# A change to a kernel

A Trainium2 kernel in Tile for eight cores. Each change is traced through the code before it is run; then its result is given, and at the end why.

## The inputs

From the reference program:

~~~python
D_MODEL = 1024
BATCH = 1
SEQ = 1024
DEPTH = 1
DEC_BATCH = 1
DEC_SEQ = 512
PAST_LEN = 128
D_S5 = D_MODEL // 2
S5_GROUP = 16
S5_GROUPS = D_S5 // S5_GROUP
S5_STATE = 64
N_DIR = 2
D_CONV = D_MODEL // 2
CONV_WIDTH = 3
N_MEM = 256
XATTN_HEADS = 4
XATTN_HEAD_DIM = D_MODEL // XATTN_HEADS
D_FF = -(-8 * D_MODEL // (3 * 256)) * 256
N_GATES = 2
D_IN = D_S5 + 3 * D_CONV + N_GATES * D_MODEL
EPS = 1e-6
DT_MIN = 1e-3
DT_MAX = 1e-1
kernel_name = "hybrid_s5_shortconv_memxattn_encoder"
~~~

The reference program's inputs, by name, type and shape, before any split over the cores:

~~~text
x_prompt: bfloat16 [1, 1024, 1024]
x_sample: bfloat16 [1, 512, 1024]
mem_prompt: bfloat16 [1, 256, 1024]
mem_sample: bfloat16 [1, 256, 1024]
norm_mix_g: bfloat16 [1, 1024]
w_in: bfloat16 [1, 1024, 4096]
b_gate: bfloat16 [1, 2048]
s5_a_re: bfloat16 [1, 2, 32, 64]
s5_a_im: bfloat16 [1, 2, 32, 64]
s5_log_dt: bfloat16 [1, 2, 32]
s5_b_re: bfloat16 [1, 2, 32, 64, 16]
s5_b_im: bfloat16 [1, 2, 32, 64, 16]
s5_c_re: bfloat16 [1, 2, 32, 16, 64]
s5_c_im: bfloat16 [1, 2, 32, 16, 64]
s5_d: bfloat16 [1, 512]
w_glu_a: bfloat16 [1, 512, 1024]
w_glu_b: bfloat16 [1, 512, 1024]
conv_w: bfloat16 [1, 3, 512]
w_conv_out: bfloat16 [1, 512, 1024]
w_o: bfloat16 [1, 1024, 1024]
norm_xattn_g: bfloat16 [1, 1024]
norm_mem_g: bfloat16 [1, 1024]
w_q: bfloat16 [1, 1024, 1024]
w_kv: bfloat16 [1, 1024, 2048]
w_xo: bfloat16 [1, 1024, 1024]
norm_ffn_g: bfloat16 [1, 1024]
w_gate_up: bfloat16 [1, 1024, 5632]
w_down: bfloat16 [1, 2816, 1024]
norm_final_g: bfloat16 [1024]
~~~

## The kernel

This version passes the check below. Parts that the changes do not touch are left out, as marked.

~~~python
import math
import ml_dtypes
import numpy as np
import concourse.bass as bass
from concourse import mybir
from concourse.libnrt import PhysicalAddress, get_dma_mask_from_physical, logical_to_physical_core_id
ALL = ("core_a", "core_b", "hbm")
F32 = mybir.dt.float32
BF16 = mybir.dt.bfloat16
FP16 = mybir.dt.float16
AF = mybir.ActivationFunctionType
ALU = mybir.AluOpType
EPS = 1e-6
GROUPS = [list(range(8))]
MAGIC = 12582912.0
TWO_PI = 6.283185
# ... lines 17 to 27 left out
def _consts():
    ident = np.eye(128, dtype=np.float32)
    eg = np.zeros((128, 4, 240), np.float32)
# ... lines 31 to 39 left out
    ones = np.ones((128, 128), np.float32)
    cb = np.concatenate([4.0 * ident, eg.reshape(128, -1), sel, ones], axis=1)
    kk = np.zeros((8, 18), np.float32)
# ... lines 43 to 47 left out
        kk[dg, 17] = 1
    kph = np.concatenate([np.arange(128), np.arange(64), np.arange(64), np.arange(128)]).astype(np.float32)
    m0 = (np.arange(128) < 64).astype(np.float32)
    cols = np.stack([m0, 1 - m0, -m0, m0 - 1, TWO_PI * (2 * m0 - 1), np.full(128, EPS)], 1)
    cf = np.concatenate([np.tile(kk.reshape(1, -1), (128, 1)), np.tile(kph[None], (128, 1)), cols], axis=1)
    hm = np.ones((8, 4), np.float32)
    hm[0, 0] = hm[0, 2] = 0
    hm[7, 1] = hm[7, 3] = 0
    return ident.astype(ml_dtypes.bfloat16), cb.astype(ml_dtypes.bfloat16), cf.astype(np.float32), hm
def kernel(tc, ins, outs):
    nc = tc.nc
    from contextlib import ExitStack
    with ExitStack() as st:
        st.enter_context(nc.allow_non_contiguous_dma(reason="small parameter loads"))
        st.enter_context(nc.allow_low_precision(reason="bf16 activations"))
        cst = st.enter_context(tc.tile_pool(name="cst", bufs=1))
        act = st.enter_context(tc.tile_pool(name="act", bufs=1))
        tmp = st.enter_context(tc.tile_pool(name="tmp", bufs=2))
        wring = st.enter_context(tc.tile_pool(name="wring", bufs=7))
        psp = st.enter_context(tc.tile_pool(name="psp", bufs=8, space=bass.MemoryType.PSUM))
        def psum(dt=F32):
            return psp.tile([128, 512] if dt == F32 else [128, 1024], dt, tag="ps", name="ps")
        rot = st.enter_context(tc.tile_pool(name="rot", bufs=5))
        class View:
            def __init__(self, ap):
                self.ap = ap
            def __getitem__(self, key):
                return self.ap[key]
        def shared(tag, shape, dt, cap):
            t = act.tile([128, cap], dt, tag=tag, name=tag)
            names = "abc"[: len(shape)]
            n = int(np.prod(shape))
            pat = f"p ({' '.join(names)}) -> p {' '.join(names)}"
            return View(t[:, 0:n].rearrange(pat, **dict(zip(names, shape))))
        def ring3(dt=BF16):
            t = rot.tile([128, 8, 192], BF16, tag="r3", name="r3")
            return t if dt == BF16 else View(t[:].bitcast(dt))
        V, S, G, P = nc.vector, nc.scalar, nc.gpsimd, nc.tensor
        pid = nc.sync.partition_id()
        idd = nc.inline_tensor(_consts()[0], name="id_const")
        cb_np, cf_np, hm_np = _consts()[1:]
        cbd = nc.inline_tensor(cb_np, name="cb_const")
        cfd = nc.inline_tensor(cf_np, name="cf_const")
        hmd = nc.inline_tensor(hm_np, name="hm_const")
        identt = cst.tile([128, 128], BF16, name="identt")
        cb = cst.tile([128, cb_np.shape[1]], BF16, name="cb")
        cf = cst.tile([128, cf_np.shape[1]], F32, name="cf")
        hm = cst.tile([4, 1], F32, name="hm")
        xt1 = act.tile([128, 1024], BF16, name="xt1")
        xt2 = act.tile([64, 1024], BF16, name="xt2")
        xt3 = act.tile([128, 1024], BF16, tag="xf0", name="xf0")
        prg = cst.tile([128, 128], BF16, name="prg")
        prm = cst.tile([128, 128], BF16, name="prm")
        ldc = cst.tile([128, 1], BF16, name="ldc")
# ... lines 102 to 104 left out
        warm = cst.tile([128, 512], BF16, name="warm")
        V.memset(warm[:], 0.0)
        nhalf = cst.tile([128, 4], F32, name="nhalf")
        ss12 = cst.tile([128, 2], F32, name="ss12")
        rr12 = cst.tile([128, 2], F32, name="rr12")
        V.memset(ss12[:], 1.0)
        V.memset(nhalf[:], -0.5)
        ur = act.tile([128, 8, 192], BF16, tag="ur", name="ur")
        ycr = act.tile([128, 8, 512], BF16, tag="ycr", name="ycr")
        U = act.tile([128, 4, 256], BF16, name="U")
        GCS = shared("gh", [8, 2, 256], BF16, 4224)
        bblk = act.tile([128, 8, 240], BF16, name="bblk")
        qT = act.tile([128, 8, 192], BF16, tag="qT", name="qT")
        w_in = ins["w_in"][0].rearrange("(k p) m -> p k m", p=128)
        def wblock(src_ap, shape, after=None):
            n = int(np.prod(shape))
            assert n <= 4096
            t = wring.tile([128, 4096], BF16, tag="w", name="w")
            if after is not None:
                V.tensor_copy(t[0:1, 0:1], after)
            v = t[:, 0:n]
            v = v.rearrange("p (a b) -> p a b", a=shape[0])
            nc.sync.dma_start(out=v, in_=src_ap)
# ... lines 128 to 198 stand in the diff
            def norm_T(xt, rows, dst, g, rr=None, mask=None, act_half=False, on_act=False):
                if rr is None:
                    ss = tmp.tile([128, 1], F32, tag="ss", name="ss")
                    square_sum(xt, rows, ss[0:rows])
                    rt = tmp.tile([128, 1], F32, tag="rr", name="rr")
                    rr = rt[0:rows, 0:1]
                    rsq(rr, ss[0:rows])
                if mask is not None:
                    V.tensor_tensor(rr[0:4], rr[0:4], mask, ALU.mult)
                dg_ = tmp.tile([128, 128], FP16, tag="dg_", name="dg_")
                if on_act:
                    S.mul(dg_[0:rows], ident[0:rows], rr)
                else:
                    V.tensor_scalar(dg_[0:rows], ident[0:rows], rr, None, ALU.mult)
                n = dst.shape[2]
                for q in range(2):
                    pt = psum()
                    for k in range(4):
                        P.matmul(pt[:, k * 128 : k * 128 + n], lhsT=xt[:, (q * 4 + k) * 128 : (q * 4 + k) * 128 + 128], rhs=dg_[0:rows, 0:n], start=True, stop=True)
                    pv = pt[:].rearrange("p (k t) -> p k t", k=4)[:, :, 0:n]
                    if g is None:
                        S.copy(dst[:, q * 4 : q * 4 + 4], pv)
                        continue
                    gs = g[:, q * 4 : q * 4 + 4]
                    if act_half and q == 1:
                        for k in range(4):
                            S.activation(dst[:, q * 4 + k], pv[:, k], AF.Copy, scale=gs[:, k : k + 1])
                    else:
                        V.tensor_tensor(dst[:, q * 4 : q * 4 + 4], pv, gs.unsqueeze(2).to_broadcast([128, 4, n]), ALU.mult)
            gcol = cst.tile([128, 5, 8], F32, name="gcol")
            pc = psum(BF16)
            P.transpose(pc[:, 0:8], prg[0:8, :], ident[0:8, 0:8])
            pw_ = psum()
            for i in range(3):
                P.matmul(pw_[:], lhsT=warm[:, 0:128], rhs=warm[:], start=True, stop=True)
            V.tensor_copy(gcol[:, 0, :], pc[:, 0:8])
# ... lines 235 to 240 stand in the diff
            usb = act.tile([128, 4, 192], BF16, name="usb")
            wu4 = w_u.rearrange("p k (c t) -> p k t c", t=4)
            for tp in range(2):
                ps = psum()
                for i in range(2):
                    t = tp * 2 + i
                    for k in range(8):
                        P.matmul(ps[:, i * 192 : i * 192 + 192], lhsT=wu4[:, k, t], rhs=xT[:, k, 0:192], start=(k == 0), stop=(k == 7))
                v = ps[:, 0:384].rearrange("p (t c) -> p t c", t=2)
                for i in range(2):
                    o = usb[:, tp * 2 + i].rearrange("p (s c) -> p c s", s=8)
                    V.tensor_copy(o[:, 0:16, :], v[:, i, 0:128].rearrange("p (c s) -> p c s", s=8))
                    V.tensor_copy(o[:, 16:24, :], v[:, i, 128:192].rearrange("p (c s) -> p c s", s=8))
            with tc.collective(replica_groups=GROUPS, shared_outs=[ur[0:64]], sems=1, stream="s5") as cc:
                inc = cc.remote_dma_broadcast_einops(
# ... lines 256 to 271 stand in the diff
            cT = act.tile([128, 2, 8, 16], F32, name="cT")
            V.tensor_copy(cT[:], pc[:, 0:256].rearrange("p (i d c) -> p i d c", i=2, d=8))
            bg, cw, dcol = pcol[:, 0:16], pcol[:, 16:28].rearrange("p (i k) -> p k i", i=3), pcol[:, 28:32]
            def small(name, n=8, dt=F32):
                return act.tile([128, n], dt, name=name)
            are, aim, ldt = s5c[:, 0:8], s5c[:, 8:16], s5c[:, 32:40]
            dt_, rho, tau, tr = small("dt_"), small("rho"), small("tau"), small("tr")
            S.activation(dt_[:], ldt, AF.Exp)
# ... lines 280 to 282 left out
            def frac(x, scratch):
                V.tensor_scalar(scratch, x, MAGIC, -MAGIC, ALU.add, ALU.add)
                V.tensor_tensor(x, x, scratch, ALU.subtract)
            frac(tau[:], tr[:])
# ... lines 287 to 289 left out
            V.tensor_tensor(EX, kk, rho[:].unsqueeze(2).to_broadcast([128, 8, 18]), ALU.mult)
            S.activation(EX, EX, AF.Exp)
            r8 = small("r8")
            S.activation(r8[:], rho[:], AF.Exp, scale=8.0)
            V.tensor_tensor(AN, kk, tau[:].unsqueeze(2).to_broadcast([128, 8, 18]), ALU.mult)
            frac(AN, tsc[:])
# ... lines 296 to 320 stand in the diff
            G.tensor_copy(D0[:], r8[:].unsqueeze(2).to_broadcast([128, 8, 192]))
            G.memset(D0[:, :, 0:1], 0.0)
            G.memset(D0[:, 0:4, 128:129], 0.0)
            G.memset(D0[:, 4:8, 64:65], 0.0)
            nr, den, fr, fi, q1, al, be, nal = (small(f"s_{i}") for i in range(8))
            c17, s17 = CS[:, :, 17], SN[:, :, 17]
            V.tensor_scalar(nr[:], c17, -1.0, None, ALU.add)
            V.tensor_tensor(den[:], are, are, ALU.mult)
            V.tensor_tensor(q1[:], aim, aim, ALU.mult)
            V.tensor_tensor(den[:], den[:], q1[:], ALU.add)
# ... lines 331 to 354 left out
            WST = act.tile([128, 8, 8, 16], BF16, name="WST")
            scb = act.tile([128, 8192], FP16, tag="kva", name="kva")
            scf = scb[:].bitcast(F32)
            w4a, w4b = (scf[:, i * 1152 : i * 1152 + 1024].rearrange("p (a b c) -> p a b c", a=8, b=8) for i in range(2))
            def bc_k(x, n):
                return x.unsqueeze(3).to_broadcast([128, 8, n, 16])
            def bc_p(x, n):
                return x.unsqueeze(2).to_broadcast([128, 8, n, 16])
# ... lines 363 to 370 stand in the diff
            V.scalar_tensor_tensor(UV[:, 0], C0, M0, UV[:, 4], ALU.mult, ALU.add)
            V.tensor_scalar(UV[:, 4], C0, NM1, None, ALU.mult)
            V.scalar_tensor_tensor(UV[:, 1], S0, NM0, UV[:, 4], ALU.mult, ALU.add)
            V.tensor_scalar(UV[:, 4], S0, NM0, None, ALU.mult)
# ... lines 375 to 388 stand in the diff
            def gates(blk, m0, tps=(0, 1)):
                for tp in tps:
                    ps = psum()
                    for i in range(2):
                        mm(ps[:, i * 192 : i * 192 + 192], blk, tp * 2 + i, xT[:, :, 0:192])
                    for i in range(2):
# ... lines 395 to 462 stand in the diff
                P.transpose(pw[:, dg * 128 : dg * 128 + 128], WST[:, dg].rearrange("p s c -> p (s c)"), ident)
# ... lines 464 to 470 stand in the diff
                for g in range(4):
                    dg = d * 4 + g
                    ps = psum()
                    for i in range(2):
                        lh = WS[:, dg, i * 64 : i * 64 + 128]
                        rhs = U[:, g, 0:192] if d == 0 else U[:, g, 191::-1]
                        P.matmul(ps[:, i * 192 : i * 192 + 192], lhsT=lh, rhs=rhs, start=True, stop=True)
                    ab = tmp.tile([128, 2, 192], BF16, tag="ab", name="ab")
                    V.tensor_tensor(ab[:], ps[:, 0:384].rearrange("p (i c) -> p i c", i=2), CSI[:, dg], ALU.mult)
                    V.tensor_tensor(srot[:, dg], ab[:, 0], ab[:, 1], ALU.add)
            for d in range(2):
                V.tensor_tensor_scan(
                    gst[:, d * 4 : d * 4 + 4].rearrange("p g c -> p (g c)"),
                    D0[:, d * 4 : d * 4 + 4].rearrange("p g c -> p (g c)"),
                    srot[:, d * 4 : d * 4 + 4].rearrange("p g c -> p (g c)"),
                    0.0, ALU.mult, ALU.add,
                )
                for g in range(4):
# ... lines 489 to 495 stand in the diff
                for i in (1, 2):
# ... lines 497 to 502 stand in the diff
                n = 0
                for s in range(8):
                    cf_ = CA[:, g].rearrange("p k c -> p (k c)")
                    P.matmul(
                        pm[:, g * 128 + s * 16 : g * 128 + 128], lhsT=bblk[:, g, (7 - s) * 16 : (7 - s) * 16 + 128], rhs=cf_[:, 0 : (8 - s) * 16],
# ... lines 508 to 510 left out
                for s in range(8):
                    cb_ = CA[:, 4 + g].rearrange("p k c -> p (k c)")
                    P.matmul(
                        pm[:, g * 128 : g * 128 + (s + 1) * 16], lhsT=bblk[:, 4 + g, (7 - s) * 16 : (7 - s) * 16 + 128], rhs=cb_[:, (8 - s) * 16 : 144],
                        start=False, stop=(s == 7), skip_group_check=True,
                    )
# ... lines 517 to 535 stand in the diff
                for g in range(4):
                    o = ps[:, g * 128 : g * 128 + 128]
                    P.matmul(o, lhsT=U[:, g, b * 128 : b * 128 + 128], rhs=Mi[:, g], start=True, stop=False)
                    for i, tab in ((0, CA), (1, CB)):
                        P.matmul(o, lhsT=GCS[:, g, i, b * 128 : b * 128 + 128], rhs=tab[:, g, 1:9].rearrange("p k c -> p (k c)"), start=False, stop=False)
                    for i, tab in ((0, CA), (1, CB)):
                        lh = GCS[:, 4 + g, i, b * 128 : b * 128 + 128]
                        P.matmul(o, lhsT=lh, rhs=tab[:, 4 + g, 0:8].rearrange("p k c -> p (k c)"), start=False, stop=(i == 1))
                y = act.tile([128, 512], BF16, name=nm)
                n = 128 if b == 0 else 64
                S.activation(
                    y[0:n].rearrange("q (g p s) -> q g s p", s=8, g=4),
                    ps[0:n].rearrange("q (g s p) -> q g s p", g=4, s=8),
                    AF.Gelu_apprx_tanh,
                )
                yout.append(y)
            with tc.collective(replica_groups=GROUPS, shared_outs=[ycr[:]], sems=1, stream="s5") as cc:
# ... lines 553 to 583 stand in the diff
                ps = psum()
                for fi_ in range(2):
                    ft = fp * 2 + fi_
                    for s in range(8):
                        P.matmul(
                            ps[:, fi_ * 192 + s * 24 : fi_ * 192 + s * 24 + 24],
                            lhsT=ycv[:, ft * 128 : ft * 128 + 128, s], rhs=sel24, start=True, stop=True,
                        )
                v = ps[:, 0:384].rearrange("p (f s c) -> p f c s", f=2, s=8)
                for o, c0, c1 in ((0, 0, 16), (128, 16, 24)):
                    n = (c1 - c0) * 8
# ... lines 595 to 600 stand in the diff
            pss = {}
            def steps(ps, tile, a, b):
                lo, hi, ops = tile
                for q in range(a, min(b, len(ops))):
                    w = ops[q][1].shape[-1]
                    o0 = ops[q][2] if len(ops[q]) > 2 else 0
                    P.matmul(ps[:, lo + o0 : lo + o0 + w], lhsT=ops[q][0], rhs=ops[q][1], start=(q == 0), stop=(q == len(ops) - 1), skip_group_check=True)
# ... lines 608 to 631 left out
        def dense(ws, rhs, m):
            blk, c = ws[m // 4], (m % 4) * 128
            return [(blk[:, k, c : c + 128], rhs[:, k]) for k in range(8)]
        def two(ps, n=192):
            return ps[:, 0 : 2 * n].rearrange("p (t c) -> p t c", t=2)
        with tc.manual_schedule(engines=ET_PE):
            wga = wblock(ins["w_glu_a"][0].rearrange("(k p) m -> p k m", p=128), (4, 1024))
            wgb = wblock(ins["w_glu_b"][0].rearrange("(k p) m -> p k m", p=128), (4, 1024))
            mg = ring3(FP16)
            def glu_evac(m):
                def f(ps):
# ... lines 643 to 645 left out
                    V.scalar_tensor_tensor(t1[:], tb[:], 1.0, ps[:, 0:192], ALU.add, ALU.mult)
                    V.scalar_tensor_tensor(t1[:], tg[:, m], 1.0, t1[:], ALU.add, ALU.mult)
                    V.tensor_tensor(mg[:, m], t1[:], cg[:, m], ALU.add)
                return f
            run(
                [
                    (
                        [(lo, lo + 192, [(w_[:, k, m * 128 : m * 128 + 128], yT[:, k]) for k in range(4)]) for lo, w_ in ((192, wgb), (0, wga))],
                        glu_evac(m),
                    )
                    for m in range(8)
# ... lines 657 to 663 stand in the diff
            sq = ring3()
            def wo_tile(i, m):
                ops = dense(wo, mg, m)
                ops.append((xt1[:, m * 128 : m * 128 + 128], ident4))
                ops.append((xt2[:, m * 128 : m * 128 + 128], ident4[0:64, 0:64], 128))
                return (i * 192, i * 192 + 192, ops[0:1] + ops[8:] + ops[1:8])
            def wo_evac(tp):
                def f(ps):
                    v = two(ps)
                    sl = slice(tp * 2, tp * 2 + 2)
                    V.tensor_tensor(hg[:, sl], v, gq[:, sl].unsqueeze(2).to_broadcast([128, 2, 192]), ALU.mult)
# ... lines 675 to 694 left out
            def scores(h):
# ... lines 696 to 707 left out
                for b in range(2):
                    S.activation(
                        pb_[:, b], sc[:, b * 256 : b * 256 + 256], AF.Exp,
                        bias=mx[:, b : b + 1], scale=ra[:, b : b + 1], accum_out=sm[:, b : b + 1],
# ... lines 712 to 806 left out
            for q in range(11):
                t = wring.tile([128, 4096], BF16, tag="w", name="w")
                blk = t[:].rearrange("p (k two m) -> p k two m", k=8, two=2)
# ... lines 810 to 830 left out
        def to_rank0(fo, n, gas, stream):
            bufs = [g_ for g_, _ in gas]
            with tc.collective(replica_groups=GROUPS, shared_outs=bufs, sems=1, stream=stream) as cc:
                for arm in tc.SwitchCoreId([mybir.EngineType.Pool], n=256):
# ... lines 835 to 837 left out
                    if rank == 0:
                        cc.wait_entry_barrier(synchronizes=bufs)
                        inc = sum(bin(get_dma_mask_from_physical(core(k), core(0))).count("1") for k in range(1, 8))
                        cc.wait_inc(cc.sems[0], inc * len(gas), acquire=bufs)
                    else:
                        to = PhysicalAddress.from_phys(core(0), node_id=arm.node_id_4)
                        for g_, sl in gas:
                            cc.remote_dma(
                                g_[:, rank, :], fo[0:n, sl], remote_sem=cc.sems[0], pid=to.pnc, routing_id=to.rid,
                                dma_engine_mask=get_dma_mask_from_physical(core(rank), core(0)),
                            )
        gb0 = act.tile([128, 8192], FP16, tag="kva", name="kva")
        gb1 = act.tile([128, 8, 512], BF16, tag="ycr", name="ycr")
# ... lines 851 to 922 left out
        with tc.manual_schedule(engines=ET_PE):
            finish(2)
        send(2)
~~~

## The check

Each version is built for the chip and then run in the instruction-level simulator with its race detector on. The run must end, and the outputs must be finite and agree with the reference within bounds. A version can fail by a data race, a semaphore race, a deadlock, NaN or inf, wrong values, a read of memory that it has not written, or a refusal by the build. The simulator fills memory that was never written with NaN and refuses most reads of bytes that still belong to an earlier tile. Tile gives a tile its slot at its first write; tiles of one tag take their slots in the order in which the code first writes them, while other ready work may be reordered; a deadlock over slots is found when the kernel is built. The race detector takes semaphore waits and drains, with what follows from them, as order. Queue order serves between TensorE's matmuls and transposes, except in the row-tile case below; on another engine it does not order a compute instruction's write after an earlier compute instruction's read, whatever the distance. It also counts as data races, when nothing orders them, two engines on one PSUM bank and 32-partition quadrant, reads included; two matmuls from different row tiles of one tiling mode into one bank and quadrant; and two Pool instructions in which different Q7 cores both read or both write the same 16 partitions, the cores being counted from each operand's start partition. A wait on an engine's compute instruction covers its earlier compute instructions. Most reads of SBUF or PSUM bytes last written under another tensor's name are refused, padding included.

## Change 1, to the kernel above

~~~diff
--- before.py
+++ after.py
@@ -128,71 +128,70 @@
             return v
         brw = cst.tile([128, 2, 8, 16], BF16, name="brw")
         crw = cst.tile([128, 2, 2, 64], BF16, name="crw")
-        for i, nm in enumerate(["s5_a_re", "s5_a_im"]):
-            nc.scalar.dma_start(
-                out=prm[i * 8 : i * 8 + 8, :].rearrange("r (h n) -> r h n", h=2),
-                in_=ins[nm][0].rearrange("d g n -> (d g) n").unsqueeze(1).to_broadcast([8, 2, 64]),
-            )
-        G.dma_start(out=ldc[32:40, :], in_=ins["s5_log_dt"][0].rearrange("d (g o) -> (d g) o", o=1))
-        G.dma_start(out=prm[40:56, :], in_=ins["b_gate"][0].rearrange("(k p) -> k p", p=128))
-        G.dma_start(out=prm[56:68, :], in_=ins["conv_w"][0].rearrange("i (k p) -> (i k) p", p=128))
-        G.dma_start(
-            out=prm[68:72, :].rearrange("g (s p) -> g s p", s=8),
-            in_=ins["s5_d"][0].rearrange("(g p) -> g p", p=16).unsqueeze(1).to_broadcast([4, 8, 16]),
-        )
-        for i, nm in enumerate(["s5_c_re", "s5_c_im"]):
-            G.dma_start(
-                out=crw[:, i],
-                in_=ins[nm][0].rearrange("d g p n -> (d g p) n").unsqueeze(1).to_broadcast([128, 2, 64]),
-            )
+        E = mybir.EngineType
+        def rsq(out, ss, n=1024):
+            V.tensor_scalar(out, ss, 1.0 / n, EPS, ALU.mult, ALU.add)
+            G.tensor_tensor(out, out, nhalf[0 : out.shape[0], 0 : out.shape[1]], ALU.pow)
         xp, xs = ins["x_prompt"][0], ins["x_sample"][0]
         nc.sync.dma_start(out=xt1[:], in_=xp[bass.ds(pid * 128, 128), :])
         nc.sync.dma_start(out=xt2[:], in_=xs[bass.ds(pid * 64, 64), :])
-        sq1 = tmp.tile([128, 1024], BF16, tag="sqj", name="sqj", bufs=1)
-        S.activation(sq1[:], xt1[:], AF.Square, accum_out=ss12[:, 0:1])
-        V.scalar_tensor_tensor(U[0:64].rearrange("p a b -> p (a b)"), xt2[:], 1.0, xt2[:], ALU.mult, ALU.mult, accum_out=ss12[0:64, 1:2])
-        V.tensor_scalar(rr12[:], ss12[:], 1.0 / 1024, EPS, ALU.mult, ALU.add)
-        G.tensor_tensor(rr12[:], rr12[:], nhalf[:, 0:2], ALU.pow)
-        for i, nm in enumerate(["s5_b_re", "s5_b_im"]):
-            for h in range(2):
-                G.dma_start(out=brw[h * 64 : h * 64 + 64, i], in_=ins[nm][0].rearrange("d g n p -> n (d g) p"))
-        for i, nm in enumerate(["norm_xattn_g", "norm_mem_g", "norm_ffn_g", "norm_final_g"]):
-            src = ins[nm] if nm == "norm_final_g" else ins[nm][0]
-            G.dma_start(out=prg[8 + i * 8 : 16 + i * 8, :], in_=src.rearrange("(k p) -> k p", p=128))
-        nc.scalar.dma_start(out=identt[:], in_=idd[:, :])
-        nc.scalar.dma_start(out=prg[0:8, :], in_=ins["norm_mix_g"][0].rearrange("(k p) -> k p", p=128))
+        for i, (src, row) in enumerate([(xp, (pid * 128 + 1023) % 1024), (xp, (pid * 128 + 128) % 1024), (xs, (pid * 64 + 511) % 512), (xs, (pid * 64 + 64) % 512)]):
+            nc.sync.dma_start(out=xt3[i : i + 1, :], in_=src[bass.ds(row, 1), :])
+        nc.sync.dma_start(out=hm[:], in_=hmd[bass.ds(pid, 1), :].rearrange("a p -> p a"))
         wub = wring.tile([128, 4096], BF16, tag="w", name="w")
         w_u = wub[:].rearrange("p (a b) -> p a b", a=8)
         for i in range(2):
             nc.sync.dma_start(out=w_u[:, i * 4 : i * 4 + 4], in_=w_in[:, i * 4 : i * 4 + 4, 0:512])
         nc.sync.dma_start(out=cf[:], in_=cfd[:, :])
-        nc.sync.dma_start(out=xt3[0:1, :], in_=xp[bass.ds((pid * 128 + 1023) % 1024, 1), :])
-        nc.sync.dma_start(out=xt3[1:2, :], in_=xp[bass.ds((pid * 128 + 128) % 1024, 1), :])
-        nc.sync.dma_start(out=xt3[2:3, :], in_=xs[bass.ds((pid * 64 + 511) % 512, 1), :])
-        nc.sync.dma_start(out=xt3[3:4, :], in_=xs[bass.ds((pid * 64 + 64) % 512, 1), :])
-        nc.sync.dma_start(out=hm[:], in_=hmd[bass.ds(pid, 1), :].rearrange("a p -> p a"))
-        G.memset(ur[64:128].bitcast(F32), 0.0)
-        G.memset(ycr[:].bitcast(F32), 0.0)
-        G.memset(U[:, :, 192:256], 0.0)
-        G.memset(GCS[:, :, :, 192:256], 0.0)
-        G.memset(GCS[:, 0:4, :, 0:1], 0.0)
-        G.memset(GCS[:, 4:8, :, 191:192], 0.0)
-        G.memset(bblk[:].bitcast(F32), 0.0)
-        w_g2 = [wblock(w_in[:, :, 3072:3584], (8, 512))]
-        w_g2.append(wblock(w_in[:, :, 3584:4096], (8, 512)))
-        ident, ident4 = identt[:], cb[:, 0:128]
-        eg = cb[:, 128:1088].rearrange("q (g c) -> q g c", g=4)
-        sel24, ones = cb[:, 1088:1112], cb[:, 1112:1240]
-        kk = cf[:, 0:144].rearrange("q (d k) -> q d k", d=8)
-        kph = cf[:, 144:528].rearrange("q (d c) -> q d c", d=2)
-        M0, M1, NM0, NM1, SG2PI, EPSC = (cf[:, 528 + i : 529 + i] for i in range(6))
-        with tc.manual_schedule(engines={mybir.EngineType.PE}):
+        w_gc = wblock(w_in[:, :, 1536:2048], (8, 512))
+        w_xc = wblock(w_in[:, :, 512:1024], (8, 512))
+        nc.sync.dma_start(out=cb[:], in_=cbd[:, :])
+        with tc.manual_schedule(engines={E.PE, E.Pool, E.Activation}):
+            nc.scalar.dma_start(out=identt[:], in_=idd[:, :])
+            nc.scalar.dma_start(out=prg[0:8, :], in_=ins["norm_mix_g"][0].rearrange("(k p) -> k p", p=128))
+            for i, nm in enumerate(["s5_a_re", "s5_a_im"]):
+                nc.scalar.dma_start(
+                    out=prm[i * 8 : i * 8 + 8, :].rearrange("r (h n) -> r h n", h=2),
+                    in_=ins[nm][0].rearrange("d g n -> (d g) n").unsqueeze(1).to_broadcast([8, 2, 64]),
+                )
+            G.dma_start(out=ldc[32:40, :], in_=ins["s5_log_dt"][0].rearrange("d (g o) -> (d g) o", o=1))
+            G.dma_start(out=prm[40:56, :], in_=ins["b_gate"][0].rearrange("(k p) -> k p", p=128))
+            G.dma_start(out=prm[56:68, :], in_=ins["conv_w"][0].rearrange("i (k p) -> (i k) p", p=128))
+            G.dma_start(
+                out=prm[68:72, :].rearrange("g (s p) -> g s p", s=8),
+                in_=ins["s5_d"][0].rearrange("(g p) -> g p", p=16).unsqueeze(1).to_broadcast([4, 8, 16]),
+            )
+            G.memset(ur[64:128].bitcast(F32), 0.0)
+            sq1 = tmp.tile([128, 1024], BF16, tag="sqj", name="sqj", bufs=1)
+            ss3 = cst.tile([128, 1], F32, name="ss3")
+            rr3 = cst.tile([128, 1], F32, name="rr3")
+            S.activation(warm[:, 3:4], nhalf[:, 0:1], AF.Square)
+            S.activation(sq1[:], xt1[:], AF.Square, accum_out=ss12[:, 0:1])
+            V.scalar_tensor_tensor(U[0:64].rearrange("p a b -> p (a b)"), xt2[:], 1.0, xt2[:], ALU.mult, ALU.mult, accum_out=ss12[0:64, 1:2])
+            rsq(rr12[:], ss12[:])
+            sq3_ = tmp.tile([128, 1024], BF16, tag="sqj", name="sqj", bufs=1)
+            S.activation(sq3_[:], xt3[:], AF.Square, accum_out=ss3[:])
+            for i, nm in enumerate(["s5_c_re", "s5_c_im"]):
+                G.dma_start(
+                    out=crw[:, i],
+                    in_=ins[nm][0].rearrange("d g p n -> (d g p) n").unsqueeze(1).to_broadcast([128, 2, 64]),
+                )
+            rsq(rr3[:], ss3[:])
+            for i, nm in enumerate(["s5_b_re", "s5_b_im"]):
+                for h in range(2):
+                    G.dma_start(out=brw[h * 64 : h * 64 + 64, i], in_=ins[nm][0].rearrange("d g n p -> n (d g) p"))
+            for i, nm in enumerate(["norm_xattn_g", "norm_mem_g", "norm_ffn_g", "norm_final_g"]):
+                src = ins[nm] if nm == "norm_final_g" else ins[nm][0]
+                G.dma_start(out=prg[8 + i * 8 : 16 + i * 8, :], in_=src.rearrange("(k p) -> k p", p=128))
+            ident, ident4 = identt[:], cb[:, 0:128]
+            eg = cb[:, 128:1088].rearrange("q (g c) -> q g c", g=4)
+            sel24, ones = cb[:, 1088:1112], cb[:, 1112:1240]
+            kk = cf[:, 0:144].rearrange("q (d k) -> q d k", d=8)
+            kph = cf[:, 144:528].rearrange("q (d c) -> q d c", d=2)
+            M0, M1, NM0, NM1, SG2PI, EPSC = (cf[:, 528 + i : 529 + i] for i in range(6))
             pw_ = psum()
-            for i in range(12):
+            for i in range(11):
                 P.matmul(pw_[:], lhsT=warm[:, 0:128], rhs=warm[:], start=True, stop=True)
-            def rsq(out, ss, n=1024):
-                V.tensor_scalar(out, ss, 1.0 / n, EPS, ALU.mult, ALU.add)
-                G.tensor_tensor(out, out, nhalf[0 : out.shape[0], 0 : out.shape[1]], ALU.pow)
             def square_sum(xt, rows, ss):
                 sqj = tmp.tile([128, 1024], BF16, tag="sqj", name="sqj", bufs=1)
                 S.activation(sqj[0:rows], xt, AF.Square, accum_out=ss)
@@ -235,6 +234,13 @@
             xT = act.tile([128, 8, 196], FP16, name="xT")
             norm_T(xt1[:], 128, xT[:, :, 0:128], gcol[:, 0, :], rr=rr12[:, 0:1], act_half=True)
             norm_T(xt2[:], 64, xT[:, :, 128:192], gcol[:, 0, :], rr=rr12[0:64, 1:2], act_half=True)
+            V.tensor_copy(prm[32:40, :], ldc[32:40, 0:1].to_broadcast([8, 128]))
+            s5c = cst.tile([128, 40], F32, name="s5c")
+            pcol = cst.tile([128, 32], F32, name="pcol")
+            pc = psum(BF16)
+            P.transpose(pc[:, 0:128], prm[:], ident)
+            V.tensor_copy(s5c[:], pc[:, 0:40])
+            V.tensor_copy(pcol[:], pc[:, 40:72])
             def mm(ps_ap, blk, m, rhs, kts=8):
                 for k in range(kts):
                     P.matmul(ps_ap, lhsT=blk[:, k, m * 128 : m * 128 + 128], rhs=rhs[:, k, :], start=(k == 0), stop=(k == kts - 1))
@@ -256,16 +262,12 @@
                     ur[0:64], usb[:], remote_sem=cc.sems[0], rearrange="R (S p) t c -> S (t p) R c"
                 )
                 cc.wait_inc(cc.sems[0], inc, acquire=[ur[0:64]])
-            norm_T(xt3[:], 128, xT[:, :, 192:196], gcol[:, 0, :], mask=hm[:])
-            V.tensor_copy(prm[32:40, :], ldc[32:40, 0:1].to_broadcast([8, 128]))
-            s5c = cst.tile([128, 40], F32, name="s5c")
-            pc = psum(BF16)
-            P.transpose(pc[:, 0:64], prm[0:64, :], ident[0:64, 0:64])
-            V.tensor_copy(s5c[:], pc[:, 0:40])
-            pcol = cst.tile([128, 32], F32, name="pcol")
-            pc = psum(BF16)
-            P.transpose(pc[:, 0:128], prm[:], ident)
-            V.tensor_copy(pcol[:], pc[:, 40:72])
+            norm_T(xt3[:], 128, xT[:, :, 192:196], gcol[:, 0, :], rr=rr3[:], mask=hm[:])
+            w_gb = wblock(w_in[:, :, 1024:1536], (8, 512), after=usb[0:1, 3, 191:192])
+            w_g2 = [wblock(w_in[:, :, 3072:3584], (8, 512))]
+            w_g2.append(wblock(w_in[:, :, 3584:4096], (8, 512)))
+            w_g0a = wblock(w_in[:, :, 2048:2560], (8, 512))
+            w_g0b = wblock(w_in[:, :, 2560:3072], (8, 512))
             pc = psum(BF16)
             for i in range(2):
                 P.transpose(pc[:, i * 128 : i * 128 + 128], crw[:, i].rearrange("p a n -> p (a n)"), ident)
@@ -296,25 +298,11 @@
             tau8 = small("tau8")
             V.tensor_scalar(tau8[:], tau[:], 8.0, None, ALU.mult)
             frac(tau8[:], tr[:])
-            PA = shared("sc1", [8, 192], F32, 1536)
-            PB = shared("sc0", [8, 192], F32, 1536)
-            for d in range(2):
-                V.tensor_tensor(
-                    PA[:, d * 4 : d * 4 + 4], kph[:, d].unsqueeze(1).to_broadcast([128, 4, 192]),
-                    tau8[:, d * 4 : d * 4 + 4].unsqueeze(2).to_broadcast([128, 4, 192]), ALU.mult,
-                )
-            frac(PA[:], PB[:])
             S.activation(SN, AN, AF.Sin, scale=TWO_PI)
             S.activation(CS, AN, AF.Sin, scale=TWO_PI / 2)
             CSI = act.tile([128, 8, 2, 192], BF16, name="CSI")
-            S.activation(PB[:], PA[:], AF.Sin, scale=TWO_PI / 2)
-            S.activation(CSI[:, :, 1, :], PA[:], AF.Sin, scale=SG2PI)
-            S.activation(PB[:], PB[:], AF.Square)
             S.activation(CS, CS, AF.Square)
             V.tensor_scalar(CS, CS, -2.0, 1.0, ALU.mult, ALU.add)
-            V.tensor_scalar(CSI[:, :, 0, :], PB[:], -2.0, 1.0, ALU.mult, ALU.add)
-            V.memset(CSI[:, 0:4, :, 127:128], 0.0)
-            V.memset(CSI[:, 4:8, :, 63:64], 0.0)
             V.tensor_tensor(CS, CS, EX, ALU.mult)
             V.tensor_tensor(SN, SN, EX, ALU.mult)
             D0 = act.tile([128, 8, 192], F32, name="D0")
@@ -363,8 +351,6 @@
             V.tensor_tensor(w4a[:], bc_k(X, 8), bc_p(brw[:, 0], 8), ALU.mult)
             V.tensor_tensor(w4b[:], bc_k(Y, 8), bc_p(brw[:, 1], 8), ALU.mult)
             V.tensor_tensor(WST[:], w4a[:], w4b[:], ALU.add)
-            G.tensor_copy(bblk[:, 0:4, 112:128], WST[:, 0:4, 7, :])
-            G.tensor_copy(bblk[:, 4:8, 112:128], WST[:, 4:8, 0, :])
             C0, S0 = CS[:, :, 0:9], SN[:, :, 0:9]
             UV = act.tile([128, 5, 8, 9], F32, name="UV")
             V.tensor_scalar(UV[:, 4], S0, NM1, None, ALU.mult)
@@ -375,14 +361,68 @@
             V.scalar_tensor_tensor(UV[:, 2], C0, M1, UV[:, 4], ALU.mult, ALU.add)
             V.tensor_scalar(UV[:, 4], S0, NM1, None, ALU.mult)
             V.scalar_tensor_tensor(UV[:, 3], C0, NM0, UV[:, 4], ALU.mult, ALU.add)
+            PA = shared("sc1", [8, 192], F32, 1536)
+            PB = shared("sc0", [8, 192], F32, 1536)
+            for d in range(2):
+                V.tensor_tensor(
+                    PA[:, d * 4 : d * 4 + 4], kph[:, d].unsqueeze(1).to_broadcast([128, 4, 192]),
+                    tau8[:, d * 4 : d * 4 + 4].unsqueeze(2).to_broadcast([128, 4, 192]), ALU.mult,
+                )
+            frac(PA[:], PB[:])
             CA = act.tile([128, 8, 9, 16], BF16, name="CA")
             CB = act.tile([128, 8, 9, 16], BF16, name="CB")
             c4a = scf[:, 2304:3456].rearrange("p (a b c) -> p a b c", a=8, b=9)
-            c4b = scf[:, 0:1152].rearrange("p (a b c) -> p a b c", a=8, b=9)
-            for dst, iu, iv in ((CA, 0, 1), (CB, 2, 3)):
+            c4b = ycr[:].rearrange("p a b -> p (a b)").bitcast(F32)[:, 0:1152].rearrange("p (a b c) -> p a b c", a=8, b=9)
+            def ctable(dst, iu, iv):
                 G.tensor_tensor(c4a[:], bc_k(UV[:, iu], 9), bc_p(cT[:, 0], 9), ALU.mult)
                 G.tensor_tensor(c4b[:], bc_k(UV[:, iv], 9), bc_p(cT[:, 1], 9), ALU.mult)
                 G.tensor_tensor(dst[:], c4a[:], c4b[:], ALU.add)
+            gcs = act.tile([128, 4, 196], FP16, tag="zc", name="zc")
+            xcs = act.tile([128, 4, 196], FP16, name="xcs")
+            for blk, dst in ((w_gc, gcs), (w_xc, xcs)):
+                for tp in range(2):
+                    pg = psum()
+                    for i in range(2):
+                        mm(pg[:, i * 196 : i * 196 + 196], blk, tp * 2 + i, xT)
+                    S.copy(dst[:, tp * 2 : tp * 2 + 2], pg[:, 0:392].rearrange("p (t c) -> p t c", t=2))
+            z = act.tile([128, 4, 196], FP16, name="z")
+            for o, i0, n in ((1, 0, 128), (131, 128, 64)):
+                G.tensor_tensor(z[:, :, o : o + n], xcs[:, :, i0 : i0 + n], gcs[:, :, i0 : i0 + n], ALU.mult)
+            for j, o in enumerate((0, 129, 130, 195)):
+                G.tensor_tensor(z[:, :, o : o + 1], xcs[:, :, 192 + j : 193 + j], gcs[:, :, 192 + j : 193 + j], ALU.mult)
+            cw2 = act.tile([128, 4, 3], F32, name="cw2")
+            V.tensor_scalar(cw2[:], cw, 2.0, None, ALU.mult)
+            ctable(CA, 0, 1)
+            S.activation(PB[:], PA[:], AF.Sin, scale=TWO_PI / 2)
+            S.activation(CSI[:, :, 1, :], PA[:], AF.Sin, scale=SG2PI)
+            S.activation(PB[:], PB[:], AF.Square)
+            V.tensor_scalar(CSI[:, :, 0, :], PB[:], -2.0, 1.0, ALU.mult, ALU.add)
+            V.memset(CSI[:, 0:4, :, 127:128], 0.0)
+            V.memset(CSI[:, 4:8, :, 63:64], 0.0)
+            cvin = act.tile([128, 4, 192], FP16, name="cvin")
+            gbs = act.tile([128, 4, 192], FP16, name="gbs")
+            for tp in range(2):
+                pb = psum()
+                for i in range(2):
+                    mm(pb[:, i * 192 : i * 192 + 192], w_gb, tp * 2 + i, xT[:, :, 0:192])
+                S.copy(gbs[:, tp * 2 : tp * 2 + 2], pb[:, 0:384].rearrange("p (t c) -> p t c", t=2))
+            G.memset(U[:, :, 192:256], 0.0)
+            for g in range(4):
+                ps = psum()
+                for s in range(8):
+                    P.matmul(
+                        ps[:, 0:192].rearrange("p (r c) -> p r c", r=8), lhsT=eg[:, g, (7 - s) * 16 : (7 - s) * 16 + 128],
+                        rhs=ur[:, :, s * 24 : s * 24 + 24], start=(s == 0), stop=(s == 7),
+                    )
+                v = ps[:, 0:192].rearrange("p (r c) -> p r c", r=8)
+                S.copy(U[:, g, 0:128].rearrange("p (r c) -> p r c", r=8), v[:, :, 0:16])
+                S.copy(U[:, g, 128:192].rearrange("p (r c) -> p r c", r=8), v[:, :, 16:24])
+            G.memset(GCS[:, :, :, 192:256], 0.0)
+            G.memset(GCS[:, 0:4, :, 0:1], 0.0)
+            G.memset(GCS[:, 4:8, :, 191:192], 0.0)
+            G.memset(bblk[:].bitcast(F32), 0.0)
+            G.tensor_copy(bblk[:, 0:4, 112:128], WST[:, 0:4, 7, :])
+            G.tensor_copy(bblk[:, 4:8, 112:128], WST[:, 4:8, 0, :])
             hbg = act.tile([128, 16], F32, name="hbg")
             V.tensor_scalar(hbg[:], bg, 0.5, None, ALU.mult)
             tg = act.tile([128, 16, 192], FP16, name="tg")
@@ -395,68 +435,6 @@
                         m = m0 + tp * 2 + i
                         S.activation(tg[:, m], ps[:, i * 192 : i * 192 + 192], AF.Tanh, bias=hbg[:, m : m + 1], scale=0.5)
             gates(w_g2[0], 8)
-            gates(w_g2[1], 12)
-            w_gc = wblock(w_in[:, :, 1536:2048], (8, 512))
-            w_xc = wblock(w_in[:, :, 512:1024], (8, 512), after=usb[0:1, 3, 191:192])
-            nc.sync.dma_start(out=cb[:], in_=cbd[:, :])
-            w_gb = wblock(w_in[:, :, 1024:1536], (8, 512))
-            pgs = [psum(), psum()]
-            for tp in range(2):
-                pg = pgs[tp]
-                for i in range(2):
-                    mm(pg[:, i * 196 : i * 196 + 196], w_gc, tp * 2 + i, xT)
-            z = act.tile([128, 4, 196], FP16, name="z")
-            for tp in range(2):
-                px, pg = psum(), pgs[tp]
-                for i in range(2):
-                    mm(px[:, i * 196 : i * 196 + 196], w_xc, tp * 2 + i, xT)
-                xc = tmp.tile([128, 2, 196], FP16, tag="xc", name="xc")
-                S.copy(xc[:], px[:, 0:392].rearrange("p (t c) -> p t c", t=2))
-                pgv = pg[:, 0:392].rearrange("p (t c) -> p t c", t=2)
-                zz = z[:, tp * 2 : tp * 2 + 2]
-                for o, i0, n in ((1, 0, 128), (131, 128, 64)):
-                    V.tensor_tensor(zz[:, :, o : o + n], xc[:, :, i0 : i0 + n], pgv[:, :, i0 : i0 + n], ALU.mult)
-                zh = zz[:, :, 0:1]
-                for j, o in enumerate((0, 129, 130, 195)):
-                    V.tensor_tensor(zz[:, :, o : o + 1], xc[:, :, 192 + j : 193 + j], pgv[:, :, 192 + j : 193 + j], ALU.mult)
-            cw2 = act.tile([128, 4, 3], F32, name="cw2")
-            V.tensor_scalar(cw2[:], cw, 2.0, None, ALU.mult)
-            cvin = act.tile([128, 4, 192], FP16, name="cvin")
-            gbs = act.tile([128, 4, 192], FP16, name="gbs")
-            for tp in range(2):
-                pb = psum()
-                for i in range(2):
-                    mm(pb[:, i * 192 : i * 192 + 192], w_gb, tp * 2 + i, xT[:, :, 0:192])
-                S.copy(gbs[:, tp * 2 : tp * 2 + 2], pb[:, 0:384].rearrange("p (t c) -> p t c", t=2))
-            pc = psum(BF16)
-            P.transpose(pc[:, 0:128], prg[:], ident)
-            V.tensor_copy(gcol[:, 1:5, :], pc[:, 8:40].rearrange("p (i k) -> p i k", i=4))
-            gq = act.tile([128, 8], F32, name="gq")
-            V.tensor_scalar(gq[:], gcol[:, 1, :], 0.25, None, ALU.mult)
-            w_g0a = wblock(w_in[:, :, 2048:2560], (8, 512))
-            w_g0b = wblock(w_in[:, :, 2560:3072], (8, 512))
-            mtb = wring.tile([128, 4096], BF16, tag="w", name="w")
-            mtv = mtb[:].rearrange("p (i f) -> p i f", i=4)
-            for i in range(2):
-                nc.sync.dma_start(
-                    out=mtv[:, i * 2 : i * 2 + 2, :], in_=ins["mem_prompt" if i == 0 else "mem_sample"][0].rearrange("(i p) f -> p i f", p=128)
-                )
-            mt = [mtv[:, i] for i in range(4)]
-            wkvb = wring.tile([128, 4096], BF16, tag="w", name="w")
-            wkv = wkvb[:, 0:2048].rearrange("p (k two m) -> p k two m", k=8, two=2)
-            w_kv = ins["w_kv"][0].rearrange("(k p) m -> p k m", p=128)
-            nc.sync.dma_start(out=wkv[:, :, 0, :], in_=w_kv[:, :, bass.ds(pid * 128, 128)])
-            nc.sync.dma_start(out=wkv[:, :, 1, :], in_=w_kv[:, :, bass.ds(pid * 128 + 1024, 128)])
-            for g in range(4):
-                ps = psum()
-                for s in range(8):
-                    P.matmul(
-                        ps[:, 0:192].rearrange("p (r c) -> p r c", r=8), lhsT=eg[:, g, (7 - s) * 16 : (7 - s) * 16 + 128],
-                        rhs=ur[:, :, s * 24 : s * 24 + 24], start=(s == 0), stop=(s == 7),
-                    )
-                v = ps[:, 0:192].rearrange("p (r c) -> p r c", r=8)
-                S.copy(U[:, g, 0:128].rearrange("p (r c) -> p r c", r=8), v[:, :, 0:16])
-                S.copy(U[:, g, 128:192].rearrange("p (r c) -> p r c", r=8), v[:, :, 16:24])
             WS = act.tile([128, 8, 192], BF16, name="WS")
             pw = psum(BF16)
             for dg in range(8):
@@ -464,7 +442,14 @@
             pwv = pw[:].rearrange("p (d c) -> p d c", d=8)
             S.copy(WS[:, :, 0:128], pwv)
             V.tensor_copy(WS[:, :, 128:192], pwv[:, :, 0:64])
-            gates(w_g0a, 0, (0,))
+            gates(w_g2[1], 12)
+            ctable(CB, 2, 3)
+            G.memset(ycr[:].bitcast(F32), 0.0)
+            pc = psum(BF16)
+            P.transpose(pc[:, 0:128], prg[:], ident)
+            V.tensor_copy(gcol[:, 1:5, :], pc[:, 8:40].rearrange("p (i k) -> p i k", i=4))
+            gq = act.tile([128, 8], F32, name="gq")
+            V.tensor_scalar(gq[:], gcol[:, 1, :], 0.25, None, ALU.mult)
             srot = ring3()
             gst = ring3()
             for d in range(2):
@@ -489,7 +474,6 @@
                     dg = d * 4 + g
                     o = GCS[:, dg, :, 1:192] if d == 0 else GCS[:, dg, :, 190::-1]
                     V.tensor_tensor(o, gst[:, dg, 0:191].unsqueeze(1).to_broadcast([128, 2, 191]), CSI[:, dg, :, 0:191], ALU.mult)
-            gates(w_g0a, 0, (1,))
             zc = act.tile([128, 4, 194], FP16, name="zc")
             for k in range(4):
                 V.tensor_scalar(zc[:, k], z[:, k, 0:194], cw2[:, k, 0:1], None, ALU.mult)
@@ -497,6 +481,29 @@
                     V.scalar_tensor_tensor(zc[:, k], z[:, k, i : i + 194], cw2[:, k, i : i + 1], zc[:, k], ALU.mult, ALU.add)
             V.tensor_tensor(cvin[:, :, 0:128], zc[:, :, 0:128], gbs[:, :, 0:128], ALU.mult)
             V.tensor_tensor(cvin[:, :, 128:192], zc[:, :, 130:194], gbs[:, :, 128:192], ALU.mult)
+            mtb = wring.tile([128, 4096], BF16, tag="w", name="w")
+            mtv = mtb[:].rearrange("p (i f) -> p i f", i=4)
+            for i in range(2):
+                nc.sync.dma_start(
+                    out=mtv[:, i * 2 : i * 2 + 2, :], in_=ins["mem_prompt" if i == 0 else "mem_sample"][0].rearrange("(i p) f -> p i f", p=128)
+                )
+            mt = [mtv[:, i] for i in range(4)]
+            wkvb = wring.tile([128, 4096], BF16, tag="w", name="w")
+            wkv = wkvb[:, 0:2048].rearrange("p (k two m) -> p k two m", k=8, two=2)
+            w_kv = ins["w_kv"][0].rearrange("(k p) m -> p k m", p=128)
+            nc.sync.dma_start(out=wkv[:, :, 0, :], in_=w_kv[:, :, bass.ds(pid * 128, 128)])
+            nc.sync.dma_start(out=wkv[:, :, 1, :], in_=w_kv[:, :, bass.ds(pid * 128 + 1024, 128)])
+            w_cv = wblock(ins["w_conv_out"][0].rearrange("(k p) m -> p k m", p=128), (4, 1024))
+            gates(w_g0a, 0)
+            mss = cst.tile([128, 4], F32, name="mss")
+            mrr = cst.tile([128, 4], F32, name="mrr")
+            for i in range(4):
+                square_sum(mt[i], 128, mss[:, i : i + 1])
+            S.activation(mrr[:], mss[:], AF.Identity, bias=EPSC, scale=1.0 / 1024)
+            G.tensor_tensor(mrr[:], mrr[:], nhalf[:], ALU.pow)
+            wkvh = wkvb[:, 2048:4096].bitcast(FP16).rearrange("p (k m) -> p k m", k=8)
+            G.tensor_tensor(wkvh, wkvb[:, 0:2048].rearrange("p (k m) -> p k m", k=8), gcol[:, 2, :].unsqueeze(2).to_broadcast([128, 8, 256]), ALU.mult)
+            wkv = wkvh.rearrange("p k (two m) -> p k two m", two=2)
             Mi = act.tile([128, 4, 128], BF16, name="Mi")
             pm = psum()
             for g in range(4):
@@ -517,19 +524,16 @@
             for g in range(4):
                 V.scalar_tensor_tensor(Mi[:, g], ident, dcol[:, g : g + 1], pm[:, g * 128 : g * 128 + 128], ALU.mult, ALU.add)
             gates(w_g0b, 4)
-            S.activation(warm[:, 1:2], nhalf[:, 0:1], AF.Gelu_apprx_tanh)
-            mss = cst.tile([128, 4], F32, name="mss")
-            mrr = cst.tile([128, 4], F32, name="mrr")
-            for i in range(4):
-                square_sum(mt[i], 128, mss[:, i : i + 1])
-            rsq(mrr[:], mss[:])
-            wkvh = wkvb[:, 2048:4096].bitcast(FP16).rearrange("p (k m) -> p k m", k=8)
-            G.tensor_tensor(wkvh, wkvb[:, 0:2048].rearrange("p (k m) -> p k m", k=8), gcol[:, 2, :].unsqueeze(2).to_broadcast([128, 8, 256]), ALU.mult)
-            wkv = wkvh.rearrange("p k (two m) -> p k two m", two=2)
-            mTb = wring.tile([128, 4096], BF16, tag="w", name="w")
-            mT = mTb[:].bitcast(FP16).rearrange("p (k t) -> p k t", k=8)
-            for i in range(4):
-                norm_T(mt[i], 128, mT[:, :, i * 128 : i * 128 + 128], None, rr=mrr[:, i : i + 1], on_act=True)
+            S.activation(warm[:, 1:2], tg[:, 7, 0:1], AF.Gelu_apprx_tanh)
+            cg = ring3(FP16)
+            for tp in range(4):
+                ps = psum()
+                for i in range(2):
+                    mm(ps[:, i * 192 : i * 192 + 192], w_cv, tp * 2 + i, cvin, kts=4)
+                V.scalar_tensor_tensor(
+                    cg[:, tp * 2 : tp * 2 + 2], tg[:, 8 + tp * 2 : 10 + tp * 2], 1.0,
+                    ps[:, 0:384].rearrange("p (t c) -> p t c", t=2), ALU.add, ALU.mult,
+                )
             yout = []
             for b, nm in ((0, "yp"), (1, "ys")):
                 ps = psum()
@@ -553,31 +557,10 @@
                 i1 = cc.remote_dma_broadcast_einops(ycr[0:16], yout[0][:], remote_sem=cc.sems[0], rearrange="R (S c) e -> S c R e")
                 i2 = cc.remote_dma_broadcast_einops(ycr[32:40], yout[1][0:64], remote_sem=cc.sems[0], rearrange="R (S c) e -> S c R e")
                 cc.wait_inc(cc.sems[0], i1 + i2, acquire=[ycr[:]])
-            kvlb = act.tile([128, 1024], BF16, tag="xf1", name="xf1")
-            kvl = View(kvlb[:].bitcast(FP16))
-            ps = psum()
-            for k in range(8):
-                P.matmul(ps[:], lhsT=wkv[:, k, 0, :], rhs=mT[:, k, :], start=(k == 0), stop=(k == 7))
-            S.copy(kvl[:, 0:512], ps[:])
-            ps = psum()
+            mTb = wring.tile([128, 4096], BF16, tag="w", name="w")
+            mT = mTb[:].bitcast(FP16).rearrange("p (k t) -> p k t", k=8)
             for i in range(4):
-                for k in range(8):
-                    P.matmul(ps[:, i * 128 : i * 128 + 128], lhsT=mT[:, k, i * 128 : i * 128 + 128], rhs=wkv[:, k, 1, :], start=(k == 0), stop=(k == 7))
-            S.copy(kvl[:, 512:1024], ps[:])
-            kva = shared("kva", [8, 1024], FP16, 8192)
-            with tc.collective(replica_groups=GROUPS, shared_outs=[kva[:]], sems=1, stream="kv") as cc:
-                inc = cc.remote_dma_broadcast_einops(kva[:], kvl[:], remote_sem=cc.sems[0], repeat="R p c -> S p R c")
-                cc.wait_inc(cc.sems[0], inc, acquire=[kva[:]])
-            w_cv = wblock(ins["w_conv_out"][0].rearrange("(k p) m -> p k m", p=128), (4, 1024))
-            cg = ring3(FP16)
-            for tp in range(4):
-                ps = psum()
-                for i in range(2):
-                    mm(ps[:, i * 192 : i * 192 + 192], w_cv, tp * 2 + i, cvin, kts=4)
-                V.scalar_tensor_tensor(
-                    cg[:, tp * 2 : tp * 2 + 2], tg[:, 8 + tp * 2 : 10 + tp * 2], 1.0,
-                    ps[:, 0:384].rearrange("p (t c) -> p t c", t=2), ALU.add, ALU.mult,
-                )
+                norm_T(mt[i], 128, mT[:, :, i * 128 : i * 128 + 128], None, rr=mrr[:, i : i + 1], on_act=True)
             yT = act.tile([128, 4, 192], BF16, name="yT")
             ycv = ycr[:].rearrange("q R (e s) -> q (R e) s", s=8)
             for fp in range(2):
@@ -595,6 +578,21 @@
                     V.tensor_copy(
                         yT[:, fp * 2 : fp * 2 + 2, o : o + n].rearrange("p f (c s) -> p f c s", s=8), v[:, :, c0:c1, :]
                     )
+            kvlb = act.tile([128, 1024], BF16, tag="xf1", name="xf1")
+            kvl = View(kvlb[:].bitcast(FP16))
+            ps = psum()
+            for k in range(8):
+                P.matmul(ps[:], lhsT=wkv[:, k, 0, :], rhs=mT[:, k, :], start=(k == 0), stop=(k == 7))
+            S.copy(kvl[:, 0:512], ps[:])
+            ps = psum()
+            for i in range(4):
+                for k in range(8):
+                    P.matmul(ps[:, i * 128 : i * 128 + 128], lhsT=mT[:, k, i * 128 : i * 128 + 128], rhs=wkv[:, k, 1, :], start=(k == 0), stop=(k == 7))
+            S.copy(kvl[:, 512:1024], ps[:])
+            kva = shared("kva", [8, 1024], FP16, 8192)
+            with tc.collective(replica_groups=GROUPS, shared_outs=[kva[:]], sems=1, stream="kv") as cc:
+                inc = cc.remote_dma_broadcast_einops(kva[:], kvl[:], remote_sem=cc.sems[0], repeat="R p c -> S p R c")
+                cc.wait_inc(cc.sems[0], inc, acquire=[kva[:]])
         ET_PE = {mybir.EngineType.PE}
         def run(banks, split, ahead=4, hooks=()):
             hooks = dict(hooks)
@@ -657,7 +655,7 @@
                 ],
                 (2,),
             )
-            S.activation(warm[:, 0:1], nhalf[:, 0:1], AF.Exp)
+            S.activation(warm[:, 0:1], mg[:, 7, 0:1], AF.Exp, scale=0.0)
             wo = w1024("w_o")
             h1 = shared("sc0", [8, 192], F32, 1536)
             hg = ring3()
~~~

### Trace

1. The hunks in order.
 - Hunk 1 rebuilds the prologue. SP loads are reordered. `w_gc` and `w_xc` take early `wring` slots and `cb` loads early. Pool and Activation become manually scheduled beside PE. `ss3`/`rr3` are new, `rsq` moves up, and the memsets of U, GCS, bblk and ycr leave.
 - Hunk 2 puts the `prm` transpose before `usb`.
 - Hunk 3 passes `rr=rr3[:]` for xt3 and loads `w_gb`, `w_g2`, `w_g0a` and `w_g0b`.
 - Hunks 4 to 6 move PA/PB (tags sc1, sc0) and CSI, put `c4b` into `ycr`, and add `ctable`, `gcs` (tag zc), `xcs`, z on Pool, the U build and the memsets.
 - Hunks 7 to 10 move the gates, `ctable(CB)`, the ycr memset, the `gcol` rows, the mtb/wkvb/w_cv loads and the mem norms.
 - Hunks 11 to 13 move cg, mT and kva. The last hunk changes the source of the Exp warm-up.

2. xt3. Does the early `S.activation(sq3_[:], xt3[:], AF.Square, accum_out=ss3[:])` read unwritten rows? The DMAs write rows 0..3 only, and lines 102 to 104 are left out. The old `norm_T(xt3[:], 128, ...)` squared the same 128 rows and used them as `lhsT`, so the range read has not grown. The new `ss3` needs no memset as far as the printed lines go: `ss` in `norm_T` receives an `accum_out` into a fresh tile in the same way. `rr3` is [128,1]. `rsq` takes `nhalf[0:128, 0:1]`, and the mask touches `rr[0:4]` against `hm` [4,1]. The shapes agree.

3. Names used before they are bound. `rsq` uses `nhalf` and EPS, both earlier. `kk`, `kph`, `M0` to `EPSC`, `ident` and `eg` are bound before `norm_T`. `pcol` and `s5c` are bound in hunk 2 and used after the first s5 collective (`bg, cw, dcol`). `cw2` follows `cw`. `gq` is bound before `wo_evac`. `gates` is defined before its first call. This closes.

4. prm. `V.tensor_copy(prm[32:40, :], ldc[32:40, ...])` precedes the transpose. Its DMAs (rows 0..15, ldc, 40..72) are issued first on ACT and Pool, ahead of any Pool instruction that waits on PE. PE may wait there, but nothing upstream waits on PE. `pc[:, 0:40]` and `pc[:, 40:72]` come from one transpose of all 128 rows, as the second old transpose already had.

5. `wring`, seven slots. First writes in order: w_u, gc, xc, gb, g2a, g2b, g0a (7), then g0b (8), mtb (9), wkvb (10), w_cv (11), mTb (12), wga, wgb.
 - g0b needs w_u's slot. w_u is last read by the `wu4` matmuls, which stand before the `usb` collective.
 - mtb, wkvb and w_cv need the slots of gc, xc and gb, whose matmuls all stand above those loads in PE order.
 - mTb needs g2a, read by `gates(w_g2[0], 8)`, also above.
 - wga and wgb need g2b and g0a, read by `gates(w_g2[1], 12)` and `gates(w_g0a, 0)`.
 - The first write of gb is `V.tensor_copy(t[0:1, 0:1], after)`, with `usb` written earlier.
 No later tile waits on a read that stands after it.

6. Other rings. `r3` keeps the order srot, gst, cg, mg, sq, hg. `sqj` (bufs=1) goes sq1, sq3_, then the square sums, each written and never read again. PSUM tiles are first written by PE in code order and each, the warm-up `pw_` apart, is evacuated nearby. `pm` stays live over `gates(w_g0b, 4)`, which takes two more of eight. No cycle appears.

7. Manual Pool, ACT and PE. Can fixed order make a wait cycle? The first s5 collective's wait may block Pool. Pool runs DMAs, the memset of `ur[64:128]` and two `pow`s before it, and nothing before the wait needs Pool work after it. Then Pool does D0, z (after ACT copies of PE results), CA, the memsets, CB, the ycr memset, mrr, wkvh, then the ycr and kva collectives. Every consumer stands after its producer in the code, and every core runs the same order. How the builder places the collective's own signals under a manual Pool is not printed.

8. `c4b` in `ycr`. `ycr` holds 8*512 bf16, or 2048 fp32. The view takes 0:1152 = 8*9*16, so it fits. CA writes and reads it, then CB, then `G.memset(ycr[:].bitcast(F32), 0.0)` clears it under the same tensor. Could a faster core's `yout` land before this memset? That core's broadcast has `shared_outs=[ycr[:]]`, a buffer declared to the collective. `kva` is handled through the same `shared_outs` form, and its slot held `scb` scratch in the earlier version too, so readiness after earlier accesses must already be provided. The barrier's body is not printed, and this stays the largest unseen dependence.

9. `scb`. `w4a` is 0:1024, `w4b` 1152:2176 and `c4a` 2304:3456, all within 4096 fp32. `ctable(CB)` is its last use, and it stands before `kva` takes the tag.

10. z. Column check: 1..128, 131..194, and 0, 129, 130, 195 cover all 196. `xcs` and `gcs` are SBUF copies made by ACT, so Pool never reads PSUM; the Trainium skill's PSUM page bars GpSimd from it. All operands start at partition 0, so core k keeps the same 16 partitions in each of these Pool operations. `gcs` shares tag zc with `zc` of 194 columns. Its last reader is the z multiply, and `zc` is first written later; `zc[:, k]` is written whole before it is read.

11. U, GCS, bblk. `U[0:64]` is used as scratch by V early. Later the Pool memset writes 192:256 and `S.copy` writes 0:192 for each g, so all 256 columns are defined before the reads. GCS memsets 192:256, column 0 for d=0 and column 191 for d=1; V fills 1..191 and 0..190. The bblk memset now stands before its two copies, which stand before the `pm` matmuls. `eg` needs `cb`, loaded in the prologue.

12. PA/PB/CSI. `frac(PA[:], PB[:])` writes both, then ACT overwrites PB by Sin and Square, V forms `CSI[:, :, 0]`, and the two memsets follow, all before `srot`. `h1` (sc0) comes much later. The arithmetic is unchanged.

13. mem path. `gcol[:, 1:5]` is written before `wkvh` reads `gcol[:, 2]`. The new Identity with `bias=EPSC, scale=1.0 / 1024` equals the old multiply-add, and the scalar engine page gives func(scale*in+bias). `mrr` is complete before `S.mul`.

14. Warm-up lines. `tg[:, 7]` is written by `gates(w_g0b, 4)` (m 4..7) before the Gelu. `mg[:, 7, 0:1]` is written by `glu_evac(7)`; with scale 0 and finite input the result is 1. Writing 0.25 into `warm[:, 3:4]` only alters products nobody reads.

15. PSUM sharing. `WS` is read by S and V from one bank, and `pc` by V alone. TensorE, ACT and V on one bank are kept apart by the framework's dependence tracking on the tile. cg reads `tg` 8..15, complete after both w_g2 gates, and `cvin` is complete before `w_cv` is used.

16. Space. xcs adds 4*196*2 = 1568 bytes, and the removed tmp `xc` freed 2*784 = 1568. The largest tile of tag zc grows by 16 bytes, and ss3/rr3 are tiny. No growth worth a sum.

17. Weighing. No printed line gives a fault. The riskiest new access is Pool's scratch `c4b` inside the remote-written `ycr`. It is closed by the later `G.memset(ycr...)` and the declaration of `shared_outs=[ycr[:]]`. What remains open is unseen builder behaviour with collectives under a manual Pool. The forecast is a pass.

Verdict before the run: it passes the check (chance of passing: 73 in 100).

### Result

The version passed the check.

## Why change 1 passed

A near version produced NaN or inf:

~~~text
concourse.bass_interp.WorkerFailure: Worker process crashed during simulation: 1 (exit code 1), 2 (exit code 1), 3 (exit code 1), 4 (exit code 1), 5 (exit code 1), 6 (exit code 1), 7 (exit code 1), 8 (exit code 1)
Worker 1 raised bass_rust.NonfiniteError: dt.float16@r3_1191_set+1344:[[1536, 128], [1, 1]]_acted has 8 nonfinite elements, 6.25%
(The other workers' errors are in this exception's `raised`, and on stderr.)
~~~

From that version to this one:

~~~diff
--- before.py
+++ after.py
@@ -656,5 +656,5 @@
                 (2,),
             )
-            S.activation(warm[:, 0:1], mg[:, 7, 0:1], AF.Exp)
+            S.activation(warm[:, 0:1], mg[:, 7, 0:1], AF.Exp, scale=0.0)
             wo = w1024("w_o")
             h1 = shared("sc0", [8, 192], F32, 1536)
~~~

The place that could most easily have broken is the table warm-up in the last hunk. The old `S.activation(warm[:, 0:1], nhalf[:, 0:1], AF.Exp)` took a constant, -0.5, so Exp was always finite. The new line reads `mg[:, 7, 0:1]`, computed data from the `V.tensor_tensor(mg[:, m], t1[:], cg[:, m], ALU.add)` evacuation. Reading it ties the Exp behind the last `glu_evac`, but nothing keeps the values in the range where Exp is finite.

The near version differs in one argument only: it lacks `scale=0.0`. Its run stopped on `dt.float16@r3_1191_set+1344` with step 1536 over 128 partitions and one element each, "_acted". `mg` is an FP16 view of an `r3` tile of 8*192 = 1536 elements, and column 7*192 = 1344 is `mg[:, 7, 0]`. So the message names this operand. 8 of 128 results, 6.25%, were nonfinite after the function; Exp overflowed on large finite values: an inf or NaN in `mg` would still give NaN under `scale=0.0`, and the version with that scale passed. An fp32 exponential overflows near 88.7.

With `scale=0.0`, the ScalarE rule func(scale*in+bias) gives exp(0) = 1 for every finite input. The result goes to `warm[:, 0:1]`. The rule comes from the skill page on ScalarE; the finiteness check comes from the message.

On a chip. No chip run of this version is shown, and a pass in the simulator leaves that open.

The trace in hindsight. The forecast was right. Step 14 closed the deciding line: "with scale 0 and finite input the result is 1"; the near run shows what the scale prevents. Imprecise: step 7, "The first s5 collective's wait may block Pool", if its `cc.wait_inc` is meant. `cc.wait_inc` there, without `block_collective=True`, executes nothing; later accesses to `ur[0:64]` wait. The absence of a cycle stands. Step 6 lists `sq` before `hg`, but `hg = ring3()` stands before `sq = ring3()`, and the first lines of `wo_evac` write `hg`. Step 6 also keeps `pm` live over `gates(w_g0b, 4)`, but its last readers, the `V.scalar_tensor_tensor(Mi[:, g], ...)` loop, stand before that call in the code. Step 15 says that `WS` is read from one bank; the PSUM tile that S and V read is `pw`, and `WS` is the SBUF tile they write. None of these slips changes the forecast. Step 8 rested on an unprinted barrier body, and step 2 on lines 102 to 104; the pass settles both for the simulator. Step 15 leaned on dependence tracking for banks, which the pass bears out there. The recounted numbers hold: 1152 = 8*9*16, 1568 bytes, seven slots.

To carry over. When a function-table warm-up changes its input from a constant to computed data for ordering, check that the function stays finite over that data, or that a zero scale removes it while the input is finite.
